# A change to a kernel

A Trainium2 kernel in raw Bass. Each change is traced through the code before it is run; then its result is given, and at the end why.

## The inputs

From the reference program:

~~~python
D_MODEL = 1024
BATCH = 1
SEQ = 512
DEPTH = 2
GRID_W = 64
Q_BLOCK = 128
N_BRANCHES = 4
BRANCH_WIDTH = 256
A_Q_HEADS = 4
A_KV_HEADS = 2
A_HEAD_DIM = 64
ROPE_THETA = 10000.0
SSM_HEADS = 4
SSM_HEAD_DIM = 64
SSM_GROUPS = 2
SSM_STATE = 128
SSM_CONV = 5
SSM_CHUNK = 128
DIFF_HEADS = 4
DIFF_QK_DIM = 32
DIFF_V_DIM = 64
REL_BUCKETS = 32
REL_MAX_DIST = 128
SGU_GROUPS = 4
SGU_GROUP_DIM = 64
SGU_CHUNK = 128
N_EXPERTS = 16
EC_CAPACITY = 2
D_FF_EXPERT = 1024
PLE_DIM = 256
EPS = 1e-6
IN_SIZES = (
    A_Q_HEADS * A_HEAD_DIM, A_KV_HEADS * A_HEAD_DIM, A_KV_HEADS * A_HEAD_DIM,
    SSM_HEADS * SSM_HEAD_DIM, SSM_HEADS * SSM_HEAD_DIM,
    SSM_GROUPS * SSM_STATE, SSM_GROUPS * SSM_STATE, SSM_HEADS, SSM_HEADS,
    DIFF_HEADS * 2 * DIFF_QK_DIM, DIFF_HEADS * 2 * DIFF_QK_DIM, DIFF_HEADS * DIFF_V_DIM,
    2 * SGU_GROUPS * SGU_GROUP_DIM,
)
IN_WIDTH = sum(IN_SIZES)
CONV_CH = SSM_HEADS * SSM_HEAD_DIM + 2 * SSM_GROUPS * SSM_STATE
N_MIXERS = 2
def setup_inputs(seed=0):
    out = dict(first_inputs(seed))
    for name, value in second_inputs(seed + 1).items():
        if name != "x":
            out[name + "_2"] = value
    return out
def setup_inputs(seed=0):
    import zlib
    import numpy as np
    out = dict(_drawn_inputs(seed))
    spreads = {}
    factors = {'g_qnorm': 6.839, 'g_knorm': 6.635, 'd_skip': 2.954, 'g_ple': 3.607, 'ffn_conv_b_2': 2.77}
    for name, (base, spread) in spreads.items():
        noise = np.random.default_rng([zlib.crc32(name.encode()), seed]).standard_normal(out[name].shape)
        drawn = base * np.exp(spread * noise) if base else spread * noise
        out[name] = __import__('jax').numpy.asarray(drawn.astype(out[name].dtype))
    for name, factor in factors.items():
        out[name] = (out[name] * factor).astype(out[name].dtype)
    return out
~~~

## The kernel

This version passes the check below. Parts that the changes do not touch are left out, as marked.

~~~python
import math
from contextlib import ExitStack, contextmanager
import concourse.bass as bass
import numpy as np
from concourse import mybir
F32 = mybir.dt.float32
F32R = mybir.dt.float32r
ALU = mybir.AluOpType
ACT = mybir.ActivationFunctionType
AXX = mybir.AxisListType.X
P = 128
S = 512
D = 1024
TB = S // P
KT = D // P
EPS = 1e-6
DEPTH = 2
NEG = -1.0e30
REL_W = 1024
# ... lines 20 to 36 left out
class Signal:
# ... lines 38 to 41 left out
    def inc(self):
        self.made += 1
        return self.sem, 1
    def dma(self):
        self.made += 16
        return self.sem, 16
    def ge(self, n):
        return self.sem, self.base + n
    def own(self):
        return self.sem, self.made
# ... lines 52 to 81 left out
    def __init__(self, srcs, groups, needs=None, pre_act=None, pre_dve=None, late_rest=False):
        self.srcs, self.groups, self.needs, self.pre_act, self.pre_dve = srcs, groups, needs, pre_act, pre_dve
# ... lines 84 to 86 left out
    def __init__(self, steps, n, act=None, dve=None):
        self.steps, self.n, self.act, self.dve, self.needs, self.step_needs = steps, n, act, dve, None, {}
class Ring:
    def __init__(self, v, ctx, size, raw_slots, at=None):
        nc, sig = v.nc, v.sig
# ... lines 92 to 97 left out
        self.raw = [sb("w_raw", i, F32) for i in range(raw_slots)]
        self.w_hi, self.w_lo = [sb("w_hi", i, F32R) for i in range(2)], [sb("w_lo", i, F32R) for i in range(2)]
        self.loaded = [sig(f"w_loaded{i}") for i in range(raw_slots)]
        self.hi_made, self.lo_made = sig("w_hi_made"), sig("w_lo_made")
        self.hi_start, self.lo_start = self.hi_made.made, self.lo_made.made
        self.tiles, self.due, self.elems, self.summed = 0, {}, {}, {}
        self.highs = self.rests = 0
    def hi_ready(self, n):
        return self.hi_made.sem, self.hi_start + n + 1
    def lo_ready(self, n):
        return self.lo_made.sem, self.lo_start + n + 1
    def load(self, sp, n, srcs):
        if n in self.due:
            return
        if n >= self.RAW:
            sp.wait_ge(*self.lo_ready(n - self.RAW))
        s = self.loaded[n % self.RAW]
        for at, src in srcs:
            k, c = src.shape[1:]
            sp.dma_start(self.raw[n % self.RAW][:, at:at + k * c].rearrange("p (k c) -> p k c", k=k), src).then_inc(*s.dma())
        self.due[n], self.elems[n] = s.made, elements(srcs)
    def high(self, act, n):
# ... lines 120 to 122 left out
        act.wait_ge(self.loaded[n % self.RAW].sem, self.due[n])
        if n >= 2:
            act.wait_ge(*self.summed[n - 2])
        e = self.elems[n]
        act.activation(self.w_hi[n % 2][:, 0:e], self.raw[n % self.RAW][:, 0:e], ACT.Copy).then_inc(*self.hi_made.inc())
    def rest(self, dve, n):
        if n < self.rests:
            return
        self.rests = n + 1
        dve.wait_ge(*self.hi_ready(n))
        e = self.elems[n]
        dve.tensor_tensor(self.w_lo[n % 2][:, 0:e], self.raw[n % self.RAW][:, 0:e], self.w_hi[n % 2][:, 0:e].bitcast(F32),
                          ALU.subtract).then_inc(*self.lo_made.inc())
class Dense:
    def __init__(self, v, ctx, tiles, raw_slots=3, banks=None, at=None, ring=None, first_banks=()):
        self.v, self.tiles = v, tiles
        sig = v.sig
        self.ring = ring or Ring(v, ctx, max(t.elems for t in tiles), raw_slots, at)
        self.n0 = self.ring.tiles
        self.ring.tiles += len(tiles)
        self.first, self.flat = [], []
# ... lines 144 to 147 left out
        summed = sig("group_summed")
        for n in range(len(tiles)):
            self.ring.summed[self.n0 + n] = summed.sem, summed.base + self.first[n + 1]
        banks = banks or v.ps
        self.bank, self.before, last_in = [], [], {}
        for k in range(len(self.flat)):
            bank = first_banks[k] if k < len(first_banks) else banks[(k - len(first_banks)) % len(banks)]
# ... lines 155 to 177 left out
    def run(self, pool=None, after_load=None, side=None, lead=None, tail=None, following=()):
        v, tiles, first, flat, ring, n0 = self.v, self.tiles, self.first, self.flat, self.ring, self.n0
        act_n, dve_n, count = self.act_n, self.dve_n, len(self.tiles)
        nc, sig = v.nc, v.sig
        summed, act_took, dve_took = sig("group_summed"), sig("act_took"), sig("dve_took")
        raw = lead is not None and lead.raw
# ... lines 184 to 213 left out
        def _(act):
# ... lines 215 to 218 left out
            for n, t in enumerate(tiles):
# ... lines 220 to 227 left out
                for i, g in enumerate(t.groups):
                    if side:
                        side.act_mid(act, first[n] + i)
                    if g.act:
                        act.wait_ge(*summed.ge(first[n] + i + 1))
                        g.act(act, self.bank[first[n] + i]).then_inc(*act_took.inc())
# ... lines 234 to 242 left out
        def _(dve):
# ... lines 244 to 247 left out
            for n, t in enumerate(tiles):
# ... lines 249 to 257 left out
                for i, g in enumerate(t.groups):
# ... lines 259 to 263 left out
                    if g.dve:
                        k = first[n] + i
                        dve.wait_ge(*summed.ge(k + 1))
                        if act_n[k]:
                            dve.wait_ge(*act_took.ge(act_n[k]))
                        g.dve(dve, self.bank[k]).then_inc(*dve_took.inc())
# ... lines 270 to 287 left out
        def raw_stage(pe):
# ... lines 289 to 293 left out
            pe.wait_ge(*ring.hi_ready(n0))
            for kt in range(KT):
                pe.wait_ge(*lead.raw_high_to(kt + 1))
                for out, steps in groups:
                    pe.matmul(out[:], steps[kt][0][0], steps[kt][1][0], start=(kt == 0), stop=False)
            pe.wait_ge(*ring.lo_ready(n0))
# ... lines 300 to 309 left out
            pe.wait_ge(*ring.hi_ready(n0 + 1))
# ... lines 311 to 318 left out
            pe.wait_ge(*ring.lo_ready(n0 + 1))
            for out, steps in groups:
                for kt in range(KT):
                    last = pe.matmul(out[:], steps[kt][0][1], steps[kt][1][0], start=False, stop=(kt == KT - 1))
                last.then_inc(*lead.raw_summed.inc())
            for n in range(2, count):
                pe.wait_ge(*ring.lo_ready(n0 + n))
                for i, g in enumerate(tiles[n].groups):
                    k = first[n] + i
                    bank_free(pe, k)
                    out, steps = self.bank[k], list(operands(n, g))
                    for kt, (st, mv, _) in enumerate(steps):
                        pe.matmul(out[:], st[0], mv[0], start=(kt == 0), stop=False)
                        pe.matmul(out[:], st[0], mv[1], start=False, stop=False)
                        last = pe.matmul(out[:], st[1], mv[0], start=False, stop=(kt == KT - 1))
                    last.then_inc(*lead.raw_summed.inc())
                    tail.tail_pe(pe, k - 2)
            for k in (6, 7):
                tail.tail_pe(pe, k)
        def raw_tile_by_rows(pe):
            n = lead.tile
# ... lines 340 to 345 stand in the diff
                    w_hi, w_lo = steps[kt][0]
                    pe.matmul(out, w_hi, lead.raw_hi[:, kt, :], start=(kt == 0), stop=False)
                    pe.matmul(out, w_lo, lead.raw_hi[:, kt, :], start=False, stop=False)
            def rest(kt):
                pe.wait_ge(*lead.raw_rest_to(kt + 1))
                for out, steps in groups:
                    w_hi, w_lo = steps[kt][0]
# ... lines 353 to 358 stand in the diff
            for i in range(len(groups)):
                bank_free(pe, first[n] + i)
            last = []
            for kt in range(KT):
                pe.wait_ge(*lead.hi_done.ge(kt + 1))
                for out, steps in groups:
                    st, mv, of_w = steps[kt]
                    pe.matmul(out, st[0], mv[0], start=(kt == 0), stop=False)
                    pe.matmul(out, st[of_w], mv[not of_w], start=False, stop=False)
            if raw:
                pe.wait_ge(*summed.ge(first[n]))
            for kt in range(KT):
                pe.wait_ge(*lead.lo_done.ge(kt + 1))
                for out, steps in groups:
                    st, mv, of_w = steps[kt]
# ... lines 374 to 376 left out
            for i, ins in enumerate(last):
                ins.then_inc(*summed.inc())
        @block.tensor
        def _(pe):
            if lead:
                lead.pe_start(pe)
            if whole:
                raw_stage(pe)
# ... lines 385 to 391 stand in the diff
                    if raw and n == lead.tile:
                        raw_tile_by_rows(pe)
                    else:
                        first_tile_by_rows(pe, n)
                    for k in range(first[n], first[n + 1]):
                        if side:
# ... lines 398 to 401 left out
                for i, g in enumerate(t.groups):
# ... lines 403 to 406 left out
                    out = self.bank[k][:, 0:g.n]
                    for j, (st, mv, _) in enumerate(operands(n, g)):
                        if side and 2 * j == len(g.steps):
# ... lines 410 to 415 left out
                    last.then_inc(*summed.inc())
# ... lines 417 to 422 left out
        for k, bank in enumerate(self.bank):
            v.bank_taken[id(bank)] = [act_took.ge(act_n[k]), dve_took.ge(dve_n[k])]
        sig.stage_end()
class Norm:
    tile, raw, behind, whole_stage = 0, False, 0, False
    def __init__(self, v, turn, gains, sq, dense=None, groups=None):
        def sig(name):
            return v.sig(f"{name}{turn}")
        self.v, self.gains, self.sq, self.bank = v, gains, sq, v.ps[7]
        self.squares, self.gathered, self.summed, self.rms, self.rstd, self.rows, self.scaled, self.hi_done, self.lo_done = (
            sig(n) for n in Norm.SIGNALS)
# ... lines 434 to 440 left out
    def added(self, kt):
        return self.adds[kt]
    def squared(self, n):
        return self.squares.sem, self.squares_before + n
    def gathered_to(self, n):
        return self.gathered.sem, self.gathered_before + n
    def square(self, act, kt):
        act.wait_ge(*self.added(kt))
        act.activation(self.sq[:, kt, :], self.v.x[:, kt, :], ACT.Square).then_inc(*self.squares.inc())
    def gather_squares(self, eng):
        for kt in range(1, 6):
            eng.wait_ge(*self.squared(kt + 1))
            if kt >= 2:
                eng.wait_ge(*self.gathered_to(kt - 1))
            eng.tensor_tensor(self.sq[:, 0, :], self.sq[:, 0, :], self.sq[:, kt, :], ALU.add).then_inc(*self.gathered.inc())
    def sums(self, pe):
        pe.wait_ge(*self.gathered_to(5))
        for n, kt in enumerate((0, 6, 7)):
            if n:
                pe.wait_ge(*self.squared(kt + 1))
            for tb in range(TB):
                last = pe.matmul(self.bank[:, tb:tb + 1], self.sq[:, kt, tb * P:(tb + 1) * P], self.v.ones[:, 0:1], start=(n == 0 and tb == 0), stop=(n == 2 and tb == TB - 1))
        last.then_inc(*self.summed.inc())
    def root_table(self, act):
        act.activation(self.v.unused[:], self.v.ones[:, 0:TB], ACT.Sqrt)
    def root(self, act):
        act.wait_ge(*self.summed.ge(1))
        act.activation(self.v.rms[:], self.bank[:, 0:TB], ACT.Sqrt, scale=1.0 / D, bias=self.v.eps[:, 0:1]).then_inc(*self.rms.inc())
    def reciprocal(self, dve):
        dve.wait_ge(*self.rms.ge(1))
        dve.reciprocal(self.v.rstd[:], self.v.rms[:]).then_inc(*self.rstd.inc())
    def spread_to(self, pe, bank, per_token):
        for tb in range(TB):
            last = pe.matmul(bank[:, tb * P:(tb + 1) * P], per_token[:, tb:tb + 1].to_broadcast([P, P]), self.v.ident[:], start=True, stop=True)
        last.then_inc(*self.rows.inc())
    def spread(self, pe):
        pe.wait_ge(*self.rstd.ge(1))
        self.spread_to(pe, self.bank, self.v.rstd)
# ... lines 479 to 481 left out
        for kt in range(KT):
            dve.scalar_tensor_tensor(out=v.h_plain[:, kt, :], in0=v.x[:, kt, :], scalar=self.gains[:, kt:kt + 1], in1=self.bank[:],
                                     op0=ALU.mult, op1=ALU.mult).then_inc(*self.scaled.inc())
    def low(self, dve):
        v = self.v
        for kt in range(KT):
            dve.wait_ge(*self.hi_done.ge(kt + 1))
            dve.tensor_tensor(v.h_lo[:, kt, :], v.h_plain[:, kt, :], v.h_hi[:, kt, :].bitcast(F32), ALU.subtract).then_inc(*self.lo_done.inc())
    def tail_act(self, act, k):
        kt = self.kt_of.get(k)
        if kt is not None and kt < KT - 1:
            self.square(act, kt)
        elif kt == KT - 1:
            self.root_table(act)
# ... lines 496 to 501 left out
    def pool_start(self, pool):
        pass
    def pe_start(self, pe):
        pass
    def act_start(self, act):
        self.square(act, KT - 1)
        self.root(act)
    def dve_start(self, dve):
        self.reciprocal(dve)
    def pe_before_tile(self, pe):
        self.sums(pe)
        self.spread(pe)
    def act_main(self, act):
        v = self.v
        for kt in range(KT):
            act.wait_ge(*self.scaled.ge(kt + 1))
            act.activation(v.h_hi[:, kt, :], v.h_plain[:, kt, :], ACT.Copy).then_inc(*self.hi_done.inc())
    def dve_main(self, dve):
        self.scale(dve)
        self.low(dve)
class RawNorm(Norm):
    raw = True
    def __init__(self, v, turn, gains, sq, dense, groups, at, rows_at, low_at=None):
        super().__init__(v, turn, gains, sq, dense, groups)
        self.raw_hi, self.raw_lo = (v.nc.alloc_sbuf_tensor_at(v.name(n), [P, KT, S], F32R, offset=to) for n, to in (("raw_hi", at), ("raw_lo", low_at or at + 16 * 1024)))
# ... lines 527 to 533 stand in the diff
    def raw_high_to(self, n):
        return self.raw_high_done.sem, self.raw_before[0] + n
    def raw_rest_to(self, n):
        return self.raw_rest_done.sem, self.raw_before[1] + n
    def raw_high(self, act, kt):
        act.wait_ge(*self.added(kt))
        act.activation(self.raw_hi[:, kt, :], self.v.x[:, kt, :], ACT.Copy, scale=self.gains[:, kt:kt + 1]).then_inc(*self.raw_high_done.inc())
    def raw_rest(self, dve, kt):
        dve.wait_ge(*self.raw_high_to(kt + 1))
        dve.scalar_tensor_tensor(out=self.raw_lo[:, kt, :], in0=self.v.x[:, kt, :], scalar=self.gains[:, kt:kt + 1], in1=self.raw_hi[:, kt, :].bitcast(F32),
                                 op0=ALU.mult, op1=ALU.subtract).then_inc(*self.raw_rest_done.inc())
    def tail_act(self, act, k):
        kt = self.kt_of.get(k)
        if kt is not None and kt < self.in_tail:
            self.square(act, kt)
            self.raw_high(act, kt)
    def tail_dve(self, dve, k):
        kt = self.kt_of.get(k)
        if kt is not None and 1 <= kt <= self.rests_in_tail:
            self.raw_rest(dve, kt - 1)
    def gather_from(self, eng, first, end):
        for kt in range(first, end):
            eng.wait_ge(*self.squared(kt + 1))
            if kt >= 2:
                eng.wait_ge(*self.gathered_to(kt - 1))
            eng.tensor_tensor(self.sq[:, 0, :], self.sq[:, 0, :], self.sq[:, kt, :], ALU.add).then_inc(*self.gathered.inc())
    def tail_pool(self, pool):
        self.gather_from(pool, 1, self.gathered_in_tail)
    def pool_start(self, pool):
        self.gather_from(pool, self.gathered_in_tail, KT)
    def sums(self, pe):
        pe.wait_ge(*self.gathered_to(KT - 1))
        for tb in range(TB):
            last = pe.matmul(self.bank[:, tb:tb + 1], self.sq[:, 0, tb * P:(tb + 1) * P], self.v.ones[:, 0:1], start=(tb == 0), stop=(tb == TB - 1))
        last.then_inc(*self.summed.inc())
    def act_start(self, act):
        for kt in range(self.in_tail, KT):
            self.square(act, kt)
        for kt in range(self.in_tail, KT):
# ... lines 573 to 576 left out
        for kt in range(self.rests_in_tail, KT):
# ... lines 578 to 581 left out
    def pe_before_tile(self, pe):
        pass
    def first_tile(self, pe, high, rest):
        for kt in range(6):
            high(kt)
        self.sums(pe)
        for kt in (6, 7):
            high(kt)
        self.spread(pe)
        for kt in range(KT):
            rest(kt)
    def act_main(self, act):
        act.wait_ge(*self.rows.ge(1))
        act.activation(self.rows_kept[:], self.bank[:], ACT.Copy).then_inc(*self.rows_copied.inc())
# ... lines 596 to 602 left out
        for kt in range(KT):
# ... lines 604 to 610 left out
class RawFeatureNorm(RawNorm):
    behind, in_tail, rests_in_tail, gathered_in_tail = 1, 7, 6, 7
    def first_tile(self, pe, high, rest):
        for kt in range(6):
            high(kt)
        for kt in range(3):
# ... lines 617 to 622 left out
        for kt in range(4, KT):
            rest(kt)
    def dve_start(self, dve):
        for kt in range(self.rests_in_tail, KT):
# ... lines 627 to 629 left out
class RawAddedNorm(RawFeatureNorm):
    def tail_pool(self, pool):
        pass
    def pool_start(self, pool):
        pass
    def tail_dve(self, dve, k):
        super().tail_dve(dve, k)
        kt = self.kt_of.get(k)
# ... lines 638 to 642 left out
class RouterNorm(Norm):
# ... lines 644 to 649 left out
    def square(self, act, kt):
        act.wait_ge(*self.added(kt))
        if kt >= 3:
            act.wait_ge(*self.gathered_to(kt - 2))
        act.activation(self.square_of(kt)[:], self.v.x[:, kt, :], ACT.Square).then_inc(*self.squares.inc())
    def gain_router(self, dve):
# ... lines 656 to 659 left out
        dve.tensor_tensor(w, w, self.gains.unsqueeze(2).to_broadcast([P, KT, 16]), ALU.mult).then_inc(*self.gained.inc())
    def logits(self, pe, kt):
        v = self.v
        for tb in range(TB):
# ... lines 664 to 666 left out
    def part_logits(self, pe, first, end):
        v = self.v
        pe.wait_ge(*self.added(end - 1))
        for kt in range(first, end):
# ... lines 671 to 676 left out
        for tb in range(TB):
            last = pe.matmul(v.ps[4][:, tb * 16:(tb + 1) * 16], self.parts[:, tb * P:(tb + 1) * P], v.w_router[:, 7, 16:32], start=(tb == 0), stop=False)
        last.then_inc(*self.parts_turned.inc())
    def tail_act(self, act, k):
        super().tail_act(act, k)
        if self.kt_of.get(k) == 6:
            act.wait_ge(*self.parts_summed.ge(1))
            act.activation(self.parts[:], self.v.ps[5][:], ACT.Copy).then_inc(*self.parts_copied.inc())
    def tail_pe(self, pe, k):
        kt = self.kt_of.get(k)
# ... lines 687 to 691 left out
        if kt == 7:
            self.sum_parts(pe)
            pe.wait_ge(*self.added(6))
            self.logits(pe, 6)
    def gather_squares(self, eng):
        total = self.square_of(0)[:]
        for kt in range(1, 7):
            eng.wait_ge(*self.squared(kt + 1))
            if kt >= 2:
                eng.wait_ge(*self.gathered_to(kt - 1))
            eng.tensor_tensor(total, total, self.square_of(kt)[:], ALU.add).then_inc(*self.gathered.inc())
    def sums(self, pe):
        for n, kt in enumerate((0, 7)):
            pe.wait_ge(*(self.squared(kt + 1) if n else self.gathered_to(6)))
# ... lines 706 to 732 stand in the diff
        for i in range(2):
            act.activation(v.rel_wide[:, i * S:(i + 1) * S], v.ps[3 + i][:], ACT.Copy).then_inc(*v.sig("rel_copied").inc())
class DoubleNorm(Norm):
    def __init__(self, v, turn, gains, sq, dense, groups):
        super().__init__(v, turn, gains, sq, dense, groups)
        self.second_sum, self.x_gained, self.pair_order = v.sig("second_sum"), v.sig("x_gained"), v.sig("double_norm_order")
    def part(self, pe, kt):
        pe.wait_ge(*self.squared(kt + 1))
        for tb in range(TB):
            last = pe.matmul(self.bank[:, 2 * tb:2 * tb + 2], self.sq[:, kt, tb * P:(tb + 1) * P], self.v.ones_gain[:, kt, :],
# ... lines 743 to 745 left out
        kt = self.kt_of.get(k)
        if kt:
            self.part(pe, kt - 1)
    def tail_pool(self, pool):
        pass
# ... lines 751 to 755 left out
    def roots(self, act):
        v = self.v
        act.wait_ge(*self.summed.ge(1))
        act.activation(v.rms[:], self.sum_of(0), ACT.Sqrt, scale=1.0 / D, bias=v.eps[:, 0:1]).then_inc(*self.rms.inc())
        act.wait_ge(*self.second_sum.ge(1))
        act.activation(v.rms2[:], v.rstd2[:], ACT.Sqrt, scale=1.0 / D, bias=v.eps[:, 0:1]).then_inc(*self.rms.inc())
    def dve_start(self, dve):
# ... lines 763 to 770 left out
        dve.tensor_tensor(v.rstd2[:], v.rstd2[:], v.rstd[:], ALU.mult).then_inc(*self.rstd.inc())
    def pe_before_tile(self, pe):
        self.part(pe, KT - 1).then_inc(*self.summed.inc())
        pe.wait_ge(*self.rstd.ge(1))
        self.spread_to(pe, self.bank, self.v.rstd2)
        self.spread_to(pe, self.v.ps[6], self.v.rstd)
# ... lines 777 to 779 left out
        for kt in kts:
            dve.scalar_tensor_tensor(out=v.x[:, kt, :], in0=v.x[:, kt, :], scalar=v.gains[:, 48 + kt:49 + kt], in1=v.ps[6][:],
                                     op0=ALU.mult, op1=ALU.mult).then_inc(*self.x_gained.inc())
class RawDoubleNorm(RawNorm, DoubleNorm):
    behind, in_tail, rests_in_tail = 1, 7, 6
    def tail_pe(self, pe, k):
        kt = self.kt_of.get(k)
# ... lines 787 to 790 left out
    def pool_start(self, pool):
        pass
# ... lines 793 to 798 left out
        for kt in range(2):
            high(kt)
        self.sums(pe)
        for kt in range(2, 5):
            high(kt)
        self.spread(pe)
        for kt in range(5, KT):
            high(kt)
        for kt in range(KT):
# ... lines 808 to 813 left out
    def sums(self, pe):
        self.part(pe, KT - 2)
        self.part(pe, KT - 1).then_inc(*self.summed.inc())
    def spread(self, pe):
        pe.wait_ge(*self.rstd.ge(1))
        self.spread_to(pe, self.bank, self.v.rstd2)
        self.spread_to(pe, self.v.ps[6], self.v.rstd)
def last_norm(v, norm):
    nc, sig = v.nc, v.sig
# ... lines 823 to 825 left out
    def _(sp):
        for kt in range(KT):
            sp.wait_ge(*ready.ge(kt + 1))
            sp.dma_start(v.out[kt * P:(kt + 1) * P, :], v.x[:, kt, :]).then_inc(*stored.dma())
# ... lines 830 to 834 left out
    def _(dve):
        norm.dve_start(dve)
        dve.wait_ge(*norm.rows.ge(1))
        for kt in range(KT):
# ... lines 839 to 844 left out
def h_slices(v, kt, c0=0, n=S):
# ... lines 846 to 850 left out
def tokens_out(v, tb, cols, n, act=None, dve=None):
# ... lines 852 to 861 left out
        groups = [Group([((kt * 256 + b * P, P), (a_hi[:, kt, :], a_lo[:, kt, :])) for kt in range(kts)], S, None, add_to_x(v, 2 * c + b)) for b in range(2)]
# ... lines 863 to 865 left out
    groups = [Group([((b * D + kt * P, P), halves[b]) for b in range(2)], S, None, add_to_x(v, kt)) for kt in range(KT)]
    return Tile([(0, w_rows(w, 0, D, k0=g * 256, kt=2))], groups, needs=needs)
class SmallValues:
# ... lines 869 to 871 left out
    def load(self, sp):
        v = self.v
        sp.dma_start(v.cols[:], v.io["cols"][self.layer, :, :].rearrange("a p c -> p (a c)")).then_inc(*self.cols_loaded.dma())
        sp.dma_start(v.w_router[:, :, 0:16], v.io["w_router"][self.layer, :, :].rearrange("a (k p) e -> p (a k) e", p=P)).then_inc(*self.cols_loaded.dma())
# ... lines 876 to 899 left out
        dve.wait_ge(*self.exps.ge(3))
        order(dve.tensor_tensor(v.small[:, 4:5], v.small[:, 3:4], v.small[:, 2:3], ALU.subtract))
        order(dve.tensor_tensor(v.neg_lam, v.small[:, 4:5], c("lam_init")[:, 0:1], ALU.subtract))
def start_stage(v, norm, x_loaded):
    nc, sig = v.nc, v.sig
    W, K = REL_W, 1024
# ... lines 906 to 921 stand in the diff
        sp.wait_ge(*loaded.ge(16 * len(v.const_loads[2:])))
    @block.tensor
    def _(pe):
# ... lines 925 to 955 stand in the diff
    GQA = tuple((22 + 2 * u, 23 + 2 * u, 24 + 2 * u, 26 + 2 * u, 26 + 2 * u) for u in range(8))
    CONV = (18, 19, 21, 22, 30, 32)
    CONV_GATE = (19, 20, 22, 23, 31, 33)
    SSM = (48, 52, 56, 60)
    def __init__(self, v):
        nc, sig = v.nc, v.sig
        K = 1024
        def place(name, shape, at, dt=F32):
            return nc.alloc_sbuf_tensor_at(v.name(name), shape, dt, offset=v.layer_base + at)
        self.v, self.sig = v, sig
        self.br_hi, self.br_lo = place("branch_hi", [P, 8, S], 0, F32R), place("branch_lo", [P, 8, S], 16 * K, F32R)
# ... lines 967 to 971 left out
        self.xbc, self.z = place("xbc", [P, 6, S + 4], xbc_at), place("z", [P, 2, S], z_at)
        self.acc = place("merged", [P, KT, S], acc_at)
        self.gate = [place(f"gate{i}", [P, S], gate_at + 2 * K * i) for i in range(3)]
# ... lines 975 to 997 left out
        self.sq = [place("squares0", [P, S], 6 * K), place("squares1", [P, S], z_at), place("squares2", [P, S], z_at + 2 * K)]
# ... lines 999 to 1140 left out
        for u, (at, norm, _, _, _) in enumerate(self.DIFF):
            if at == slot:
                self.diff_maxima(dve, u)
        for u, (at, norm, _, _, _) in enumerate(self.DIFF):
            if norm == slot:
                self.diff_normalise(dve, u)
        for u, (at, norm, _, _, out) in enumerate(self.GQA):
# ... lines 1148 to 1194 left out
        sig = self.sig
# ... lines 1196 to 1203 left out
    def roots(self, act, name, n, width, tiles, banks):
        summed, logs, rstd = (self.sig(name + s) for s in ("_summed", "_logs", "_rstd"))
        for i in range(n):
            act.wait_ge(*summed.ge(i + 1))
            act.activation(tiles[i][:], banks[i][:], ACT.Ln, scale=1.0 / width, bias=self.v.eps[:, 0:1]).then_inc(*logs.inc())
        for i in range(n):
            act.wait_ge(*logs.ge(i + 1))
            act.activation(tiles[i][:], tiles[i][:], ACT.Exp, scale=-0.5).then_inc(*rstd.inc())
# ... lines 1212 to 1609 left out
    def ssm_carry(self, dve, j):
# ... lines 1611 to 1614 left out
        src, prev = self.v.ps[7], self.prev
# ... lines 1616 to 1692 left out
def mixer_first(v):
    w_in = v.io["w_in"][v.layer, :, :].rearrange("a k n -> (a k) n")
    return [[(0, w_rows(w_in, at, 256))] for at in (CU, CV)]
def mixer(v, lead, turn):
    nc, sig, layer = v.nc, v.sig, v.layer
# ... lines 1698 to 1761 left out
    def side_loads(sp, n):
        if n == 2:
            v.small_values.load(sp)
        if n == 2 and layer.start == 0:
            sp.wait_ge(*sig("rel_copied").ge(2))
            for h in range(4):
                dst = v.rel_scratch[h:h + 1, :].rearrange("a (p r w) -> (a p) r w", r=4, w=REL_W)
# ... lines 1769 to 1772 left out
        if n == 3:
            sp.wait_ge(v.rel_stored.sem, 64)
            for h in range(4):
                src = v.rel_scratch[h:h + 1, 127:127 + P * (REL_W - 1)].rearrange("a (p w) -> p (a w)", w=REL_W - 1)[:, 0:896]
# ... lines 1777 to 1780 left out
        first = n - (len(tiles) - 3)
# ... lines 1782 to 1800 left out
    after = RouterNorm(v, turn, v.gain("g_moe"), m.gate, m.acc[:, 0, :], dense, range(len(dense.flat) - KT, len(dense.flat)))
# ... lines 1802 to 1809 left out
class PleProducts:
    def __init__(self, v):
        self.v, self.ring = v, v.ring
        self.w, self.p = v.ring.tiles, v.ring.tiles + 1
        v.ring.tiles += 2
        self.summed, self.copied = v.sig("ple_product_summed"), v.sig("ple_product_copied")
        self.stored, self.loaded = v.sig("ple_product_stored"), v.sig("ple_product_loaded")
# ... lines 1817 to 1825 left out
    def rest(self, dve):
        self.ring.rest(dve, self.p)
    def product(self, pe, kt, bank_free=None):
# ... lines 1829 to 1846 left out
        for kt in range(KT):
            sp.wait_ge(*self.copied.ge(kt + 1))
            sp.dma_start(self.out[:, kt * S:(kt + 1) * S], self.kept[:, kt, :]).then_inc(*self.stored.dma())
    def load(self, sp, dst):
        sp.wait_ge(*self.all_stored)
        sp.dma_start(dst[:], self.out.rearrange("p (k t) -> p k t", k=KT)).then_inc(*self.loaded.dma())
def expert_ring(v):
    nc = v.nc
    size = 4 * D * 4
    K = 1024
# ... lines 1857 to 1859 left out
class ExpertLoads:
    NT, RING, APART, LAST = 12, 10, 3, 95
    def __init__(self, v):
        self.v, self.ring = v, expert_ring(v)
# ... lines 1864 to 1874 left out
    def issue(self, sp, g):
# ... lines 1876 to 1880 left out
        if g == self.LAST:
            for h, s in enumerate((s, self.first_landed)):
                for e in range(2):
                    c = slice(h * S, (h + 1) * S)
                    src = v.io["w_exp_down"][v.layer, pair * 2 + e, quarter * 256:(quarter + 1) * 256, c].rearrange("a (p k) n -> p (a k) n", p=P)
# ... lines 1886 to 1893 left out
def moe(v, loads, norm, products, small):
    nc, sig = v.nc, v.sig
# ... lines 1896 to 1904 left out
    with ctx:
# ... lines 1906 to 1915 left out
        onehot = sb("gather", [P, TB, P])
        sb("gather_alignment", [P, 8])
        weight = [sb(f"slot_weight{i}", [P, 1]) for i in range(2)]
        xe = sb("gathered", [P, KT, P])
# ... lines 1920 to 1934 left out
        oh, gathered, xe_taken = sig("onehot_made"), sig("rows_gathered"), sig("rows_taken")
# ... lines 1936 to 2218 left out
        small.added = lambda kt: at(sc_taken, NP - 1, kt + 1)
        small.scatter = lambda pe: tensor_scatter(pe, NP - 1, range(8))
        small.add = lambda dve: vector_add(dve, NP - 1, range(8))
    sig.stage_end()
class PleStart(RawNorm):
    whole_stage = True
    def __init__(self, v, turn, products):
        K = 1024
# ... lines 2227 to 2230 left out
        self.first = [[(0, w_rows(w_gate, c * 256, 256))] for c in range(2)]
    def added(self, kt):
        raise NotImplementedError
    def first_high(self, act):
        self.v.ring.high(act, self.v.ring.tiles)
    def pool_start(self, pool):
        pass
    def late_squares(self, dve):
        order = Order(dve, self.v.sig("dve_order"))
        for kt in (0, 2, 4, 6):
            dve.wait_ge(*self.squared(kt + 2))
            order(dve.tensor_tensor(self.sq[:, kt, :], self.sq[:, kt, :], self.sq[:, kt + 1, :], ALU.add))
        for kt in (0, 4):
            dve.tensor_tensor(self.sq[:, kt, :], self.sq[:, kt, :], self.sq[:, kt + 2, :], ALU.add).then_inc(*self.late_gathered.inc())
    def sums(self, pe):
        for n, kt in enumerate((0, 4)):
            pe.wait_ge(*self.late_gathered.ge(n + 1))
            for tb in range(TB):
                last = pe.matmul(self.bank[:, tb:tb + 1], self.sq[:, kt, tb * P:(tb + 1) * P], self.v.ones[:, 0:1], start=(n == 0 and tb == 0), stop=(n == 1 and tb == TB - 1))
        last.then_inc(*self.summed.inc())
# ... lines 2251 to 2260 left out
        for kt in range(KT):
            self.raw_high(act, kt)
        for kt in range(KT):
# ... lines 2264 to 2273 left out
        for kt in range(KT):
# ... lines 2275 to 2280 left out
def late_values(v):
    loaded = v.sig("cols_loaded")
    def load(sp, n):
        if n == 2:
            for t, src in ((v.cols2, "cols2"), (v.chunk_tri, "c_chunk_tri"), (v.chunk_mask, "c_chunk_mask")):
                sp.dma_start(t[:], v.io[src]).then_inc(*loaded.dma())
        if n == 3:
            sp.wait_ge(*loaded.ge(48))
    return load
def ple(v, lead, turn, following, next_norm):
    nc, sig, layer = v.nc, v.sig, v.layer
    def place(name, shape, at):
        return nc.alloc_sbuf_tensor_at(v.name(name), shape, F32, offset=v.layer_base + at * 1024)
    products, sq = lead.products, nc.alloc_sbuf_tensor_at(v.name("ple_squares"), [P, KT, S], F32, offset=v.h_base)
# ... lines 2295 to 2311 left out
    after = next_norm(sq, dense, range(KT))
    dense.run(lead=lead, tail=after, following=following, after_load=late_values(v) if layer.start == DEPTH - 1 else None)
# ... lines 2314 to 2316 left out
def ffn(v, layer, lead, following, next_norm):
    nc, sig = v.nc, v.sig
    FB = 22
# ... lines 2320 to 2322 left out
    with ExitStack() as ctx:
# ... lines 2324 to 2330 left out
        steps = FB // 2
# ... lines 2332 to 2393 left out
        after = next_norm(v.h_plain, dense, range(len(dense.flat) - KT, len(dense.flat)))
        dense.run(lead=lead, tail=after, following=following)
# ... lines 2396 to 2398 left out
        nc, sig = v.nc, v.sig
# ... lines 2400 to 2532 left out
def fox(v, lead, following, next_norm):
    nc, sig = v.nc, v.sig
# ... lines 2535 to 2538 left out
    with ExitStack() as ctx:
# ... lines 2540 to 2559 left out
        def forget_sums(dve):
# ... lines 2561 to 2566 left out
            dve.tensor_tensor_scan(t[1][:], t[2][:], v.ones[0:H, 0:1].to_broadcast([H, S]), 0.0, ALU.add, ALU.mult).then_inc(*rows_ready.inc())
        def forget_logs(act):
# ... lines 2569 to 2571 left out
            act.activation(t[2][:], t[1][:], ACT.Ln, bias=v.ones[0:H, 0:1]).then_inc(*f_act.inc())
# ... lines 2573 to 2579 left out
        def gain(kts):
            return lambda dve: lead.gain_x(dve, kts)
# ... lines 2582 to 2589 left out
        def forget_rows(sp, n):
            if n == 5:
                sp.wait_ge(*rows_ready.ge(1))
                sp.dma_start(scratch, t[1][:]).then_inc(*rows_out.dma())
                sp.wait_ge(*rows_out.ge(16))
            g = {5: 0, 7: 1, 10: 2, 13: 3}.get(n)
            if g is not None:
# ... lines 2597 to 2600 left out
                for i in range(4):
                    h = 4 * g + i
                    sp.dma_start(a.rows[g % 2][:, i, :], scratch[h:h + 1, :].to_broadcast([P, S])).then_inc(*a.rows_in.dma())
        dense = Dense(v, None, tiles, banks=v.ps[0:3], ring=v.ring, first_banks=v.ps[3:5])
        after = next_norm(v.h_plain, dense, range(len(dense.flat) - KT, len(dense.flat)))
        dense.run(pool=a.mask_rows, after_load=forget_rows, side=a, lead=lead, tail=after, following=following)
        return after
class GatedRecurrence:
    C, NCH = 64, 8
    def __init__(self, v, ctx, dense_done):
        nc, sig = v.nc, v.sig
# ... lines 2612 to 2624 left out
        self.decay, self.lb, self.gain = sb("chunk_decays", [P, 2, self.NCH]), sb("lower_bound", [P, 4, 8]), sb("gain_half", [P, 8])
# ... lines 2626 to 2639 left out
    def steps(self, slot):
# ... lines 2641 to 2698 left out
    def sums(self, dve, g):
        for i in range(2):
            h = 2 * g + i
            b = self.b_sum[:, i, :]
            dve.wait_ge(*self.log_ok.ge(h + 1))
            self.order(dve, dve.tensor_tensor_scan(b, self.v.chunk_mask[:], b, 0.0, ALU.mult, ALU.add))
            bv = b.rearrange("p (n c) -> p n c", c=self.C)
            if g >= 1:
                dve.wait_ge(*self.kt_ok.ge(h - 1))
            dve.tensor_tensor(self.eend[i][:].rearrange("p (n c) -> p n c", c=self.C), bv[:, :, self.C - 1:self.C].to_broadcast([P, self.NCH, self.C]),
                              bv, ALU.subtract).then_inc(*self.b_ok.inc())
            self.order(dve, dve.tensor_scalar(self.f[:, i, :], self.f[:, i, :], -1.0, 1.0, ALU.mult, ALU.add))
# ... lines 2711 to 2738 left out
        for tb in range(TB):
# ... lines 2740 to 2742 left out
        for tb in range(TB):
# ... lines 2744 to 2789 left out
        for tb in range(TB):
# ... lines 2791 to 2795 left out
    def take_out(self, act, h):
# ... lines 2797 to 2802 left out
        if h == 0:
            act.activation(self.ones_r[:], self.v.ones[:], ACT.Copy).then_inc(*self.ones_ok.inc())
# ... lines 2805 to 2817 left out
    def roots(self, act, g):
        for h in (2 * g, 2 * g + 1):
            act.wait_ge(*self.sum_ok.ge(h + 1))
            act.activation(self.rs[h % 2][:], (self.kt_ps, self.a_ps)[h % 2][:], ACT.Ln, scale=1.0 / P, bias=self.v.eps[:, 0:1]).then_inc(*self.ln_ok.inc())
# ... lines 2822 to 2839 left out
    nc, sig = v.nc, v.sig
# ... lines 2841 to 2891 left out
        after = next_norm(v.h_plain, dense, range(len(dense.flat) - KT, len(dense.flat)))
        dense.run(side=r, lead=lead, tail=after, following=following)
        return after
def program(nc, io, out):
    v = Env()
    v.nc, v.io, v.out = nc, io, out
# ... lines 2898 to 2903 left out
    with ctx:
        v.sig = Signals(nc, ctx)
# ... lines 2906 to 2909 left out
        v.iota64, v.eps = sb("iota64", [P, 64]), sb("eps", [P, 1])
        v.rms, v.rstd = (sb(n, [P, TB]) for n in ("rms", "rstd"))
# ... lines 2912 to 2914 left out
        v.h_plain = nc.alloc_sbuf_tensor_at("h_plain", [P, KT, S], F32, offset=v.h_base + 16 * D)
        v.ring_base = aligned(nc.sbuf_base)
        v.ring = Ring(v, ctx, 8 * 264, 2)
        v.ident, v.blk64, v.ones = (sb(n, [P, P]) for n in ("identity", "ones_by_64", "ones"))
# ... lines 2919 to 2938 left out
        with nc.Block() as v.block:
            with first:
                def sb1(n, shape):
                    return first.enter_context(nc.sbuf_tensor(n, shape, F32))
# ... lines 2943 to 2948 left out
                v.lam_tmp = v.conv_half[:, 0:32]
                v.small, v.expa = sb1("small", [P, 8]), sb1("exp_a", [P, 8])
                v.neg_lam, v.gq, v.gdiff = (v.small[:, i:i + 1] for i in (5, 6, 7))
                v.col = lambda n: v.cols[:, COLS[n][0]:COLS[n][0] + COLS[n][1]]
                v.layer_base = -(-nc.sbuf_base // 512) * 512
                lead = None
                for layer in range(DEPTH):
# ... lines 2956 to 2964 stand in the diff
                    with v.sig.part():
                        loads, norm = mixer(v, lead, 1 - layer % 2)
                    with v.sig.part():
                        products = PleProducts(v)
                        lead = PleStart(v, layer % 2, products)
                        moe(v, loads, norm, products, lead)
                        last = layer == DEPTH - 1
                        if last:
                            lead = ple(v, lead, 0, fox_first(v), lambda sq, dense, groups: RawDoubleNorm(v, 0, v.gain_pair, sq, dense, groups, v.layer_base + 71 * 1024, v.layer_base + 66 * 1024))
                        else:
                            now, v.layer = v.layer, slice(layer + 1, layer + 2)
                            following, next_gain, v.layer = mixer_first(v), v.gain("g_mix"), now
                            lead = ple(v, lead, 1, following, lambda sq, dense, groups: RawAddedNorm(v, 1, next_gain, sq, dense, groups, v.layer_base + 71 * 1024, v.layer_base + 66 * 1024))
# ... lines 2978 to 2983 left out
            K = 1024
# ... lines 2985 to 3071 left out
def kernel(**inputs):
# ... lines 3073 to 3076 left out
    io = {n: nc.dram_tensor(f"in_{n}", a.shape, mybir.dt.from_np(a.dtype), kind="ExternalInput").ap() for n, a in data.items()}
# ... lines 3078 to 3081 left out
~~~

## The check

Each version is built for the chip and then run in the instruction-level simulator with its race detector on. The run must end, and the outputs must be finite and agree with the reference within bounds. A version can fail by a data race, a semaphore race, a deadlock, NaN or inf, wrong values, a read of memory that it has not written, or a refusal by the build. The simulator fills memory that was never written with NaN and refuses most reads of bytes that still belong to an earlier tile. The race detector takes semaphore waits and drains, with what follows from them, as order. Queue order serves between TensorE's matmuls and transposes, except in the row-tile case below; on another engine it does not order a compute instruction's write after an earlier compute instruction's read, whatever the distance. It also counts as data races, when nothing orders them, two engines on one PSUM bank and 32-partition quadrant, reads included; two matmuls from different row tiles of one tiling mode into one bank and quadrant; and two Pool instructions in which different Q7 cores both read or both write the same 16 partitions, the cores being counted from each operand's start partition. A wait on an engine's compute instruction covers its earlier compute instructions. Most reads of SBUF or PSUM bytes last written under another tensor's name are refused, padding included.

## Change 1, to the kernel above

~~~diff
--- before.py
+++ after.py
@@ -340,6 +340,13 @@
             groups = [(self.bank[first[n] + i][:, 0:g.n], list(operands(n, g))) for i, g in enumerate(tiles[n].groups)]
             for i in range(len(groups)):
                 bank_free(pe, first[n] + i)
+            def high_high(kt):
+                pe.wait_ge(*lead.raw_high_to(kt + 1))
+                for out, steps in groups:
+                    pe.matmul(out, steps[kt][0][0], lead.raw_hi[:, kt, :], start=(kt == 0), stop=False)
+            def high_low(kt):
+                for out, steps in groups:
+                    pe.matmul(out, steps[kt][0][1], lead.raw_hi[:, kt, :], start=False, stop=False)
             def high(kt):
                 pe.wait_ge(*lead.raw_high_to(kt + 1))
                 for out, steps in groups:
@@ -353,6 +360,10 @@
                     last = pe.matmul(out, w_hi, lead.raw_lo[:, kt, :], start=False, stop=(kt == KT - 1))
                     if kt == KT - 1:
                         last.then_inc(*lead.raw_summed.inc())
+            if lead.weights_late:
+                lead.late_weights_tile(pe, high_high, high_low, rest)
+                return
+            pe.wait_ge(*ring.lo_ready(n0 + n))
             lead.first_tile(pe, high, rest)
         def first_tile_by_rows(pe, n):
             groups = [(self.bank[first[n] + i][:, 0:g.n], list(operands(n, g))) for i, g in enumerate(tiles[n].groups)]
@@ -385,7 +396,8 @@
             for n, t in enumerate(() if whole else tiles):
                 if lead and n == lead.tile:
                     lead.pe_before_tile(pe)
-                pe.wait_ge(*ring.lo_ready(n0 + n))
+                if not (raw and n == lead.tile):
+                    pe.wait_ge(*ring.lo_ready(n0 + n))
                 if t.needs:
                     pe.wait_ge(*t.needs)
                 if lead and n in ((lead.tile, lead.tile + 1) if raw else (lead.tile,)):
@@ -527,7 +539,7 @@
         self.rows_kept = v.nc.alloc_sbuf_tensor_at(v.name("rstd_rows_kept"), [P, S], F32, offset=rows_at)
         self.raw_high_done, self.raw_rest_done, self.raw_summed, self.rows_copied = (v.sig(f"{n}{turn}") for n in RawNorm.RAW_SIGNALS)
         self.raw_before = self.raw_high_done.made, self.raw_rest_done.made
-    in_tail, rests_in_tail, gathered_in_tail, first_banks = 6, 0, 5, (3, 5)
+    in_tail, rests_in_tail, gathered_in_tail, first_banks, weights_late = 6, 0, 5, (3, 5), False
     RAW_SIGNALS = ("raw_high", "raw_rest", "raw_summed", "rstd_rows_copied")
     def follow(self, dense):
         self.ring, self.next, self.raw_groups = dense.ring, dense.n0 + 1, [dense.bank[k][:, 0:g.n] for k, g in enumerate(dense.tiles[0].groups)]
@@ -706,27 +718,69 @@
             for tb in range(TB):
                 last = pe.matmul(self.bank[:, tb:tb + 1], self.square_of(kt)[:, tb * P:(tb + 1) * P], self.v.ones[:, 0:1], start=(n == 0 and tb == 0), stop=(n == 1 and tb == TB - 1))
         last.then_inc(*self.summed.inc())
-class StartNorm(Norm):
+class StartNorm(RawNorm):
+    first_banks, weights_late = (5, 7), True
     def added(self, kt):
         return self.loaded[kt // 2]
-    def gather_squares(self, dve):
-        for kt in range(1, KT):
-            dve.wait_ge(*self.squared(kt + 1))
-            if kt >= 2:
-                dve.wait_ge(*self.gathered_to(kt - 1))
-            dve.tensor_tensor(self.sq[:, 0, :], self.sq[:, 0, :], self.sq[:, kt, :], ALU.add).then_inc(*self.gathered.inc())
-    def sums(self, pe):
-        pe.wait_ge(*self.gathered_to(KT - 1))
-        for tb in range(TB):
-            last = pe.matmul(self.bank[:, tb:tb + 1], self.sq[:, 0, tb * P:(tb + 1) * P], self.v.ones[:, 0:1], start=(tb == 0), stop=(tb == TB - 1))
-        last.then_inc(*self.summed.inc())
+    def tail_act(self, act, k):
+        raise NotImplementedError
+    def first_rows(self, act):
+        act.wait_ge(*self.gains_here)
+        self.square(act, 0)
+        for kt in range(4):
+            self.raw_high(act, kt)
     def act_start(self, act):
-        pass
+        for kt in range(4, KT):
+            self.square(act, kt)
+            self.raw_high(act, kt)
+        self.root(act)
+    def square_on_vector(self, dve, kt):
+        dve.wait_ge(*self.added(kt))
+        dve.tensor_tensor(self.sq[:, kt, :], self.v.x[:, kt, :], self.v.x[:, kt, :], ALU.mult).then_inc(*self.vector_squares.inc())
+    def gather_on_vector(self, dve, kt):
+        dve.wait_ge(*self.squared(1))
+        if kt < 4:
+            dve.wait_ge(*self.vector_squares.ge(kt))
+        else:
+            dve.wait_ge(*self.squared(kt - 2))
+        if kt >= 2:
+            dve.wait_ge(*self.gathered_to(kt - 1))
+        dve.tensor_tensor(self.sq[:, 0, :], self.sq[:, 0, :], self.sq[:, kt, :], ALU.add).then_inc(*self.gathered.inc())
+    def first_sums(self, dve):
+        self.square_on_vector(dve, 1)
+        self.gather_on_vector(dve, 1)
+        for kt in (2, 3):
+            self.square_on_vector(dve, kt)
+        for kt in (2, 3):
+            self.gather_on_vector(dve, kt)
     def dve_start(self, dve):
-        pass
-    def pe_before_tile(self, pe):
-        pe.wait_ge(*self.rstd_made)
-        self.spread_to(pe, self.bank, self.v.rstd)
+        self.ring.rest(dve, self.next - 1)
+        for kt in range(4, KT):
+            self.gather_on_vector(dve, kt)
+        for kt in range(4):
+            self.raw_rest(dve, kt)
+        self.reciprocal(dve)
+        for kt in range(4, KT):
+            self.raw_rest(dve, kt)
+        self.ring.rest(dve, self.next)
+    def late_weights_tile(self, pe, high_high, high_low, rest):
+        pe.wait_ge(*self.ring.hi_ready(self.next - 1))
+        for kt in range(4):
+            high_high(kt)
+        pe.wait_ge(*self.ring.lo_ready(self.next - 1))
+        for kt in range(4):
+            high_low(kt)
+        for kt in range(4, 7):
+            high_high(kt)
+            high_low(kt)
+        self.sums(pe)
+        high_high(7)
+        high_low(7)
+        for kt in range(3):
+            rest(kt)
+        self.spread(pe)
+        for kt in range(3, KT):
+            rest(kt)
     def act_main(self, act):
         v = self.v
         super().act_main(act)
@@ -906,16 +960,19 @@
     v.rel_scratch = nc.dram_tensor("rel_scratch", [4, P * W], F32, kind="Internal").ap()
     def place(name, shape, at):
         return nc.alloc_sbuf_tensor_at(name, shape, F32, offset=v.layer_base + at)
-    v.rel_wide, onehot, table = place("rel_wide", [P, W], 84 * K), place("bucket_onehot", [32, W], 64 * K), place("rel_table", [32, P], 68 * K)
+    v.rel_wide, onehot, table = place("rel_wide", [P, W], 104 * K), place("bucket_onehot", [32, W], 108 * K), place("rel_table", [32, P], 112 * K)
     tables, loaded, early, made = sig("rel_tables_loaded"), sig("constants_loaded"), sig("norm_constants_loaded"), sig("rel_made")
-    gain_squares = sig("gain_squares")
+    gain_squares, gains_loaded, eps_made = sig("gain_squares"), sig("gains_loaded"), sig("eps_made")
+    norm.vector_squares = sig("x_squares_on_vector")
+    norm.gains_here = gains_loaded.ge(16)
     block = v.block
     @block.sync
     def _(sp):
+        first, second = mixer_first(v)
         for i in range(4):
+            if i == 2:
+                v.ring.load(sp, 0, first)
             sp.dma_start(v.x[:, 2 * i:2 * i + 2, :], v.io["x_t"].rearrange("(k p) t -> p k t", p=P)[:, 2 * i:2 * i + 2, :]).then_inc(*x_loaded[i].dma())
-        first, second = mixer_first(v)
-        v.ring.load(sp, 0, first)
         for dst, src in v.const_loads[2:]:
             sp.dma_start(dst, src).then_inc(*loaded.dma())
         v.ring.load(sp, 1, second)
@@ -925,31 +982,28 @@
         pe.wait_ge(*tables.ge(32))
         for i in range(2):
             pe.matmul(v.ps[3 + i][:], table[:], onehot[:, i * S:(i + 1) * S], start=True, stop=True).then_inc(*made.inc())
-        pe.wait_ge(*early.ge(48))
-        norm.sums(pe)
+        pe.wait_ge(*early.ge(32))
     @block.scalar
     def _(act):
+        act.dma_start(v.gains[:], v.io["gains"]).then_inc(*gains_loaded.dma())
         for dst, src in ((table[:], v.io["rel_rep"]), (onehot[:], v.io["c_onehot"])):
             act.dma_start(dst, src).then_inc(*tables.dma())
-        for dst, src in v.const_loads[0:2] + [(v.gains[:], v.io["gains"])]:
+        for dst, src in v.const_loads[0:2]:
             act.dma_start(dst, src).then_inc(*early.dma())
-        for kt in range(KT):
-            norm.square(act, kt)
-        act.wait_ge(*early.ge(48))
-        norm.root_table(act)
-        norm.root(act)
+        act.wait_ge(*eps_made.ge(1))
+        act.activation(v.unused[:, 0:1], v.eps[:, 0:1], ACT.Sqrt)
+        norm.first_rows(act)
         v.ring.high(act, 0)
     @block.vector
     def _(dve):
         order = Order(dve, sig("dve_order"))
-        dve.memset(v.eps[:], EPS)
+        dve.memset(v.eps[:], EPS).then_inc(*eps_made.inc())
         order(dve.memset(v.ones_gain[:], 1.0))
-        norm.gather_squares(dve)
-        dve.wait_ge(*early.ge(48))
+        dve.wait_ge(*norm.gains_here)
         dve.tensor_tensor(v.ones_gain[:, :, 1], v.gains[:, 48:56], v.gains[:, 48:56], ALU.mult)
         dve.tensor_tensor(v.gain_pair[:], v.gains[:, 48:56], v.gains[:, 64:72], ALU.mult).then_inc(*gain_squares.inc())
-        norm.reciprocal(dve)
-    norm.rstd_made, v.constants_here = norm.rstd.own(), loaded.own()
+        norm.first_sums(dve)
+    v.constants_here = loaded.own()
     sig.stage_end()
 class MixerWork:
     DIFF = ((9, 10, 11, 12, 12),) + tuple((11 + u, 12 + u, 13 + u, 14 + u, 14 + u) for u in range(7))
@@ -2956,9 +3010,9 @@
                     v.layer = slice(layer, layer + 1)
                     v.small_values = SmallValues(v, layer)
                     if layer == 0:
+                        x_loaded = [v.sig(f"x_loaded{i}") for i in range(4)]
                         with v.sig.part():
-                            x_loaded = [v.sig(f"x_loaded{i}") for i in range(4)]
-                            lead = StartNorm(v, 0, v.gain("g_mix"), v.h_plain)
+                            lead = StartNorm(v, 0, v.gain("g_mix"), v.h_plain, None, None, v.layer_base + 71 * 1024, v.layer_base + 66 * 1024)
                             lead.loaded = [(s.sem, s.made + 16) for s in x_loaded]
                             start_stage(v, lead, x_loaded)
                             v.x_loaded = x_loaded
~~~

### Trace

1. Hunks, in order.
 - `raw_tile_by_rows` gains `high_high`, `high_low`, a branch on `lead.weights_late`, and its own `lo_ready(n0 + n)` wait.
 - The PE loop drops the `lo_ready` wait for a raw lead tile.
 - `RawNorm` gains `weights_late = False`.
 - `StartNorm` changes base from `Norm` to `RawNorm`. It gets `first_banks = (5, 7)` and new `first_rows`, `act_start`, `square_on_vector`, `gather_on_vector`, `first_sums`, `dve_start` and `late_weights_tile`. `gather_squares`, `sums` and `pe_before_tile` go.
 - `start_stage` moves `rel_wide`, `bucket_onehot` and `rel_table` to 104, 108 and 112 K, adds `gains_loaded`, `eps_made` and `vector_squares`, and reorders the loads.
 - `program` builds `StartNorm` with `raw_hi` at 71 K and rows at 66 K.

2. Space. `raw_hi` is 8 * 512 * 4 = 16 K, at 71 to 87 K. `raw_lo` is at `at + 16 * 1024`, 87 to 103 K. `rows_kept` is at 66 to 68 K. The old `rel_wide` at 84 K and `onehot` at 64 K (64 to 68 K) would overlap these. The new places 104 to 108, 108 to 112 and 112 to 112.5 K are disjoint from them. Whether the mixer has a buffer near 104 K while `rel_wide` is live is in lines left out.

3. PE waits for weights. With `weights_late`, the first matmuls need `hi_ready(self.next - 1)`. `follow` sets `next = n0 + 1`, so that is tile n0, written by `v.ring.high(act, 0)` after `first_rows`. `high_low` reads `w_lo` after `lo_ready(next - 1)`, made by `self.ring.rest(dve, self.next - 1)`, the first call in `dve_start`. For the other raw leads that take `raw_tile_by_rows` the wait moved behind `bank_free`, still ahead of `first_tile`. The dropped wait is thus restored on both paths.

4. Accumulation flags. `high_high(0)` starts both groups; `high_low` and `rest(0..6)` are middle steps, and `rest(7)` stops. The order is `high_high` 0..3, `high_low` 0..3, then 4..6 of both, the sums into `ps[7]`, then 7. Does `(5, 7)` mean bank 7, which the sums would clear? The other value, `(3, 5)`, goes with `first_banks=v.ps[3:5]` in `fox`, so a slice giving banks 5 and 6 is the likely reading; the mixer line that uses it is left out. Banks 3 and 4 still hold the rel products.

5. Gains and eps. ACT waits `gains_here` (16) before `square` and `raw_high`; the later ACT reads follow it. DVE waits it too, before `ones_gain`. `eps_made` orders the DVE memset before the ACT table read, and `root` follows on ACT. `early` now carries two DMAs, 32, and PE waits for 32 before the spread reads `ident` and the sums read `ones`. These names are covered.

6. Squares, counted by hand. `self.square` increments `squares` for kt 0 in `first_rows` and for 4, 5, 6, 7 in `act_start`: five increments. kt 1, 2, 3 go to `vector_squares`, three increments. On DVE, gather 1 waits squared(1) and vector 1. Gather 4 waits squared(2), which is kt 4. Gather 7 waits squared(5), which is kt 7. Gathers give `gathered` 1 to 7, and `RawNorm.sums` waits for `gathered_to(7)`. DVE's and PE's counts agree.

7. DVE against ACT order. `dve_start` does rest(n0), gathers 4..7, `raw_rest` 0..3, `reciprocal`, `raw_rest` 4..7, then rest of the next tile. ACT does squares and highs 4..7, then `root`, which needs the PE sums, which need gather 7. PE has needed only `raw_high` 0..6 and the weights by then. `rest(0..2)` before `spread` needs `raw_rest` 0..2, ahead of `reciprocal`. No cycle among ACT, DVE and PE in these lines. The ACT `ring.high` of the next tile is in lines left out.

8. What else is inherited with the new base? `StartNorm` overrides `tail_act`, `act_start`, `dve_start` and `act_main`. The hunk prints the class from its header to `act_main`, and the lines after it are only the rel copies. No `pool_start` appears. Before the change `Norm.pool_start` was `pass`. Now `RawNorm.pool_start` applies: `self.gather_from(pool, self.gathered_in_tail, KT)`. `gathered_in_tail` is 5 for `RawNorm` and is not overridden, so the range is 5, 6, 7 on Pool.

9. Is it called for a mixer lead? The call sits in the omitted part of `Dense.run`. `RawAddedNorm`, which leads the mixer of layer 1, overrides `pool_start` with `pass`; `PleStart`, which leads `ple`, and `RawDoubleNorm`, which leads `fox`, do so too. `Norm` has the empty method as well. Those overrides only make sense if `run` calls `lead.pool_start(pool)` for every lead, and `RawNorm.sums` waiting for 7 needs it called.

10. Pool's first trip, kt = 5: `eng.wait_ge(*self.squared(6))`, that is `squares_before + 6`. Step 6 counts only five increments of this semaphore in the stage. The wait is not met. Could a later norm meet it? The next turn-0 user is `PleStart(v, layer % 2, products)`, whose squares come after the mixer and MoE. The mixer's Pool work, such as the squares gather of `RouterNorm` in its tail, sits behind this wait on Pool's queue. `RouterNorm.square` needs `gathered_to(kt - 2)` from kt 3 on, so ACT cannot finish the mixer and the MoE cannot be reached. The other engines run on until they need Pool, then stop.

11. Could a race be reported first? Pool's extra adds on `sq[:, 0, :]` and its extra increments of `gathered` would conflict with DVE's. Pool never passes its wait, so none of them execute. The stop comes before them.

12. Weighing. Weights, flags, gains, eps and the three-engine order close. The inherited Pool gather waits for a sixth square where five are made, on every schedule, provided `run` calls it, as the overrides indicate. The forecast is a hang with Pool at `squared(6)`. The residual doubt is the omitted call site.

Verdict before the run: it deadlocks (chance of passing: 10 in 100).

### Result

The version deadlocked.

~~~text
DeadlockException: Deadlock detected!
simulate(): machine quiescent with 53 timeline(s) still parked — deadlock:
  core 0 I-1351: parked on SemWait { wait: SyncWait { sync_type: semaphore, id: 165, ant_name: Some("pads_zeroed"), wait_mode: sem_ge_imm, wait_value: Some(2), wait_reg: None }, receive_overhead_ns: 7 }
  core 0 I-219: parked on SemWait { wait: SyncWait { sync_type: semaphore, id: 112, ant_name: Some("x_squares0"), wait_mode: sem_ge_imm, wait_value: Some(6), wait_reg: None }, receive_overhead_ns: 8 }
  core 0 I-2839: parked on SemWait { wait: SyncWait { sync_type: semaphore, id: 182, ant_name: Some("diff_copied"), wait_mode: sem_ge_imm, wait_value: Some(15), wait_reg: None }, receive_overhead_ns: 29 }
[cut]
~~~

## Trying a fix

Steps 6, 8 and 10 found it. In the cut message, I-219 waits for `x_squares0` at 6, which matches `squared(6)` in the inherited Pool gather with `squares_before` 0, while ACT makes five. `StartNorm` needs an empty `pool_start`, since DVE already gathers all seven.

~~~diff
--- before.py
+++ after.py
@@ -725,4 +725,6 @@
     def tail_act(self, act, k):
         raise NotImplementedError
+    def pool_start(self, pool):
+        pass
     def first_rows(self, act):
         act.wait_ge(*self.gains_here)
~~~

With the override, Pool adds nothing to `sq[:, 0, :]` or `gathered`; DVE's gathers 1 to 7 still give PE the seven it waits for, and the five squares made by ACT meet every DVE wait. Pool now runs ahead to its mixer work. The risk is a second fault hidden by the hang, such as a mixer buffer overlapping the tables near 104 K or a buffer Pool writes early. These rest on left-out lines and weigh modestly. Chance of passing: 85 in 100.

The patched version passed the check.

The pass confirms that nothing after the inherited Pool gather stopped the check; the patched version was not run on a chip. The patch cures the fault: it adds no wait and gives up nothing of the change, since Pool had no part in these sums. The forecast's worry about buffers near 104 K rested on left-out lines, and no such fault showed.

## Why change 1 failed

The rule is that a wait for at least a count needs increments that add up to what it names; it follows from how the code counts its signals. Before the change `Norm.pool_start` was `pass`, and Vector made every gather, so Pool waited for none of these squares. The Trainium skill's page "Debugging Trainium Hangs" lists unsatisfiable semaphore waits as a cause of hangs, so a chip would be expected to hang as well (not run).

The trace in hindsight. The forecast was right, by the true cause. Steps 6, 8 and 10 decided it.

Step 9 rested on an inference, since the call in `Dense.run` is left out; the parked instruction settles that it is made. Step 10's claim about `RouterNorm` work on Pool rested on left-out lines, and the printed part of the message does not name it. Step 4's reading of `(5, 7)` as banks 5 and 6, and step 2's doubt about buffers near 104 K, were not settled by the deadlock. The patched version keeps both places unchanged; its pass shows that the check finds no fault there, without proving the reading of the banks.

To carry over. When a class is moved to a new base, list every hook that the new base defines and the class does not override. Count the increments behind each inherited wait, above all where part of the work now signals another semaphore.
